# A change to a kernel

A Trainium2 kernel in Tile. Each change is traced through the code before it is run; then its result is given, and at the end why.

## The inputs

From the reference program:

~~~python
D_MODEL = 1024
BATCH = 1
SEQ = 1024
DEPTH = 2
GRID_W = 64
HEAD_DIM = 64
N_HEADS_TOTAL = D_MODEL // HEAD_DIM
GROUP_HEADS = N_HEADS_TOTAL // 4
GROUP_KV_HEADS = GROUP_HEADS // 2
GQA_GROUP = GROUP_HEADS // GROUP_KV_HEADS
MIX_WIDTH = 4 * GROUP_HEADS * HEAD_DIM
ROPE_THETA = 10000.0
NORM_EPS = 1e-6
Q_BLOCK = 128
NEG_INF = -1e30
NA_WIN_ROWS = 8
NA_WIN_COLS = 16
MLA_Q_RANK = D_MODEL // 4
MLA_KV_RANK = D_MODEL // 8
MLA_NOPE = HEAD_DIM
MLA_ROPE = HEAD_DIM // 2
MLA_V = HEAD_DIM
SW_WINDOW = 128
D_FF = 2816
CONV_W = 3
SPLIT_SIZES = (
    GROUP_HEADS * HEAD_DIM, GROUP_HEADS * HEAD_DIM, GROUP_HEADS * HEAD_DIM,
    MLA_Q_RANK, MLA_KV_RANK, MLA_ROPE,
    GROUP_HEADS * HEAD_DIM, GROUP_KV_HEADS * HEAD_DIM, GROUP_KV_HEADS * HEAD_DIM,
    GROUP_HEADS * HEAD_DIM, GROUP_KV_HEADS * HEAD_DIM, GROUP_KV_HEADS * HEAD_DIM,
)
IN_COLS = sum(SPLIT_SIZES)
kernel_name = 'hybrid_parallel_head_group_encoder'
_drawn_inputs = setup_inputs
def setup_inputs(seed: int = 0) -> dict:
    key = jax.random.key(seed)
    ks = jax.random.split(key, 20)
    f32 = jnp.float32
    def dense(k, shape, fan_in):
        return jax.random.normal(k, shape, f32) * fan_in ** -0.5
    def gain(k, n):
        return 1.0 + 0.05 * jax.random.normal(k, (DEPTH, n), f32)
    return {
        'x': jax.random.normal(ks[0], (BATCH, SEQ, D_MODEL), f32),
        'mix_pre_gain': gain(ks[1], D_MODEL),
        'w_in': dense(ks[2], (DEPTH, D_MODEL, IN_COLS), D_MODEL),
        'na_rpb': 0.1 * jax.random.normal(ks[3], (DEPTH, GROUP_HEADS, 2 * NA_WIN_ROWS - 1, 2 * NA_WIN_COLS - 1), f32),
        'mla_q_gain': gain(ks[4], MLA_Q_RANK),
        'mla_w_uq': dense(ks[5], (DEPTH, MLA_Q_RANK, GROUP_HEADS * (MLA_NOPE + MLA_ROPE)), MLA_Q_RANK),
        'mla_kv_gain': gain(ks[6], MLA_KV_RANK),
        'mla_w_ukv': dense(ks[7], (DEPTH, MLA_KV_RANK, GROUP_HEADS * (MLA_NOPE + MLA_V)), MLA_KV_RANK),
        'ax_q_gain': gain(ks[8], HEAD_DIM),
        'ax_k_gain': gain(ks[9], HEAD_DIM),
        'sw_sink': 0.5 * jax.random.normal(ks[10], (DEPTH, GROUP_HEADS), f32),
        'w_out': dense(ks[11], (DEPTH, MIX_WIDTH, D_MODEL), MIX_WIDTH),
        'mix_post_gain': gain(ks[12], D_MODEL),
        'ffn_pre_gain': gain(ks[13], D_MODEL),
        'w_up': dense(ks[14], (DEPTH, D_MODEL, 2 * D_FF), D_MODEL),
        'conv_w': dense(ks[15], (DEPTH, CONV_W, 2 * D_FF), CONV_W),
        'conv_b': 0.01 * jax.random.normal(ks[16], (DEPTH, 2 * D_FF), f32),
        'w_down': dense(ks[17], (DEPTH, D_FF, D_MODEL), D_FF),
        'ffn_post_gain': gain(ks[18], D_MODEL),
    }
def setup_inputs(seed=0):
    import zlib
    import numpy as np
    out = dict(_drawn_inputs(seed))
    spreads = {}
    factors = {'mla_q_gain': 3.096,
     'ax_q_gain': 4.402,
     'ax_k_gain': 4.307,
     'sw_sink': 8.0,
     'conv_b': 4.428}
    for name, (base, spread) in spreads.items():
        noise = np.random.default_rng([zlib.crc32(name.encode()), seed]).standard_normal(out[name].shape)
        drawn = base * np.exp(spread * noise) if base else spread * noise
        out[name] = jnp.asarray(drawn.astype(out[name].dtype))
    for name, factor in factors.items():
        out[name] = (out[name] * factor).astype(out[name].dtype)
    return out
~~~

## The kernel

This version passes the check below. Parts that the changes do not touch are left out, as marked.

~~~python
import math
from contextlib import ExitStack, nullcontext
import numpy as np
import concourse.bass as bass
import concourse.tile as tile
from concourse import mybir
from concourse._compat import with_exitstack
F32 = mybir.dt.float32
F32R = mybir.dt.float32r
AF = mybir.ActivationFunctionType
ALU = mybir.AluOpType
AX = mybir.AxisListType
PSUM = bass.MemoryType.PSUM
DRAM = bass.MemoryType.DRAM
D = 1024
S = 1024
NT = S // 128
NK = D // 128
DEPTH = 2
GRID_W = 64
D_FF = 2816
NFF = D_FF // 128
# ... lines 23 to 27 left out
C_Q = 1184
D_Q = 1696
P_A, P_B, P_BKR, P_C, P_D = 0, 6, 13, 14, 18
NPIECE = 22
def r32(ap):
    return ap.bitcast(F32)
P = dict(
# ... lines 35 to 45 left out
NP, NPT = 6, 5
class Kernel:
# ... lines 48 to 51 left out
    def rstd(self, out, mean, n=1):
        nc = self.nc
        nc.gpsimd.tensor_scalar(out=out, in0=mean, scalar1=EPS, scalar2=None, op0=ALU.add)
        return nc.gpsimd.tensor_tensor(out=out, in0=out, in1=self.mhalf.to_broadcast([128, n]), op=ALU.pow)
    def stat(self, n, name):
        return self.sm.tile([128, n], F32, tag=f"st{n}", name=name)
    def setup(self):
        nc, tc, ctx = self.nc, self.tc, self.ctx
        cp = self.cp = ctx.enter_context(tc.tile_pool(name="const", bufs=1))
        dr = self.dr = ctx.enter_context(tc.tile_pool(name="dram", bufs=1, space=DRAM))
        self.wp = ctx.enter_context(tc.tile_pool(name="wp", bufs=1))
        self.sm = ctx.enter_context(tc.tile_pool(name="small", bufs=8))
        self.big = ctx.enter_context(tc.tile_pool(name="big", bufs=1))
        self.banks = {}
        self.psp = ctx.enter_context(tc.tile_pool(name="ps", bufs=1, space=PSUM))
        self.mhalf = cp.tile([128, 1], F32, name="mhalf", tag="mhalf")
# ... lines 68 to 73 stand in the diff
        self.idr = cp.tile([128, 128], F32R, name="idr", tag="idr")
    def setup_gains(self, sp):
        nc = self.nc
        t = sp.tile([2 * DEPTH * NK, 128], F32, name="gct", tag="gct")
        for e, g in enumerate((self.mix_pre_gain, self.ffn_pre_gain)):
            nc.sync.dma_start(t[e * DEPTH * NK:(e + 1) * DEPTH * NK], g.rearrange("l (k p) -> (l k) p", p=128))
        nc.sync.dma_start(self.idf, self.c_ident)
        nc.vector.tensor_copy(self.idr, self.idf)
        n = 2 * DEPTH * NK
        ps = self.ps1([128, n], F32, "gcp")
        nc.tensor.transpose(ps, t, self.idf[:n, :n])
        nc.vector.tensor_copy(self.gcol.rearrange("p a l k -> p (a l k)"), ps)
    def setup_rest(self, sp):
# ... lines 87 to 90 left out
        self.rpb = self.dr.tile([nb + 128], F32, name="rpb", tag="rpb")
        zero = sp.tile([1, 64], F32, name="zero", tag="zero")
        nc.vector.memset(zero, 0.0)
        nc.sync.dma_start(self.rpb[0:64].unsqueeze(0), zero)
        nc.sync.dma_start(self.rpb[nb + 64:nb + 128].unsqueeze(0), zero)
        rt = sp.tile([DEPTH * 60, 2, 31], F32, name="rt", tag="rt")
        nc.sync.dma_start(rt[:, 0], self.na_rpb.rearrange("l h r c -> (l h r) c"))
        for nm, src in (("band", self.c_bandmask), ("colmask", self.c_colmask), ("rowmask", self.c_rowmask)):
            t = cp.tile(list(src.shape), F32, name=nm, tag=nm)
            nc.sync.dma_start(t, src)
            setattr(self, nm, t)
        self.cw = cp.tile([128, DEPTH, 4, 44], F32, name="cw", tag="cw")
        taps = []
        for l in range(DEPTH):
            for g in range(2):
                t = sp.tile([88, 128], F32, name="cwt", tag="cwt", bufs=2 * DEPTH)
                for e in range(2):
                    i = 2 * g + e
                    src = self.conv_w[l, i] if i < 3 else self.conv_b[l]
                    nc.sync.dma_start(t[44 * e:44 * e + 44], src.rearrange("(j p) -> j p", p=128))
# ... lines 111 to 120 left out
        return self.psp.tile(shape, dtype, tag="p1", name=name, bufs=2)
    def half(self, bank, whole=False):
        if bank not in self.banks:
            self.banks[bank] = dict(t=self.psp.tile([128, 512], F32, tag=bank, name=bank), n=0, last=None)
        b = self.banks[bank]
        if whole:
            return b["t"]
        b["n"] += 1
        return b["t"][:, b["n"] % 2 * 256:b["n"] % 2 * 256 + 256]
    def begin(self, bank):
        last = self.banks[bank]["last"] if bank else None
        return self.tc.issue_after(last.ins) if last else nullcontext()
    def through(self, bank, ins):
        if bank:
            self.banks[bank]["last"] = ins
    def ps2(self, name):
        return self.psp.tile([128, 1024], F32, tag="p2", name=name, bufs=2)
    def raw_weights(self, pieces, k0, kn, name):
        W = sum(p.shape[1] for p in pieces)
        raw = self.wp.tile([128, kn, W], F32, tag="raw", name=f"raw_{name}", bufs=2)
        c = 0
        for p in pieces:
            w = p.shape[1]
            self.nc.sync.dma_start(raw[:, :, c:c + w],
                                   p[k0 * 128:(k0 + kn) * 128, :].rearrange("(k p) c -> p k c", p=128))
            c += w
        return raw
    def split_weights(self, raw, name, pool=None, tag="whl", bufs=6, gain=None, into=None):
        nc, pool = self.nc, pool or self.wp
        if gain is not None and raw.shape[1] == NK:
            nc.gpsimd.tensor_tensor(out=raw, in0=raw, in1=gain.unsqueeze(2).to_broadcast(list(raw.shape)), op=ALU.mult)
            gain = None
        hi, lo = into or (pool.tile(list(raw.shape), F32R, tag=tag, name=f"w{e}_{name}", bufs=bufs) for e in ("hi", "lo"))
        if gain is None:
            nc.scalar.copy(hi, raw)
            nc.vector.tensor_tensor(out=lo, in0=raw, in1=r32(hi), op=ALU.subtract)
        else:
            for k in range(raw.shape[1]):
                nc.scalar.mul(hi[:, k, :], raw[:, k, :], gain[:, k:k + 1])
                nc.vector.scalar_tensor_tensor(out=lo[:, k, :], in0=raw[:, k, :], scalar=gain[:, k:k + 1],
                                               in1=r32(hi[:, k, :]), op0=ALU.mult, op1=ALU.subtract)
        return hi, lo
    def load_weights(self, pieces, k0, kn, name, *where, gain=None, into=None):
# ... lines 164 to 176 stand in the diff
        t = pool.tile([128, n], F32, tag=tag, name=name, bufs=bufs)
        self.nc.sync.dma_start(t, src.partition_broadcast(128))
        return t
    def transpose_split(self, src, hi, lo, n, tag):
        nc = self.nc
        for g in range(0, n, 4):
            m = min(4, n - g)
            pt = self.ps1([128, 4, 128], F32, f"pt_{tag}_{g}")
            for j in range(m):
                nc.tensor.transpose(pt[:, j, :], src[:, (g + j) * 128:(g + j + 1) * 128], self.idf)
            nc.scalar.copy(hi[:, g:g + m, :], pt[:, :m, :])
            nc.vector.tensor_tensor(out=lo[:, g:g + m, :], in0=pt[:, :m, :], in1=r32(hi[:, g:g + m, :]),
                                    op=ALU.subtract)
    def share(self, i, dtype, name, shape=(NK, 512)):
        return self.big.tile([128, *shape], dtype, tag=f"g{i}", name=name)
    def split_tiles(self, name):
        return [tuple(self.share(b + e, F32R, f"{name}_{b}{e}") for e in range(2)) for b in (2, 0)]
    @staticmethod
    def tok(h, t):
        return [x[:, :, (t % 4) * 128:(t % 4 + 1) * 128] for x in h[t // 4]]
    def row(self, ring, name):
        pool, tag, bufs = ring
        return pool.tile([128, D], F32, tag=tag, name=name, bufs=bufs)
    def square(self, junk, x, tag, y=None, gain=None, eng=None):
        nc = self.nc
        ms, rs = self.stat(1, f"ms_{tag}"), self.stat(1, f"rs_{tag}")
        nc.scalar.activation(junk, x, AF.Square, scale=1.0 / 32.0, accum_out=ms)
        with self.tc.issue_after(self.rstd(rs, ms).ins):
            if y is not None:
                (eng or nc.gpsimd).tensor_tensor(out=y, in0=y, in1=gain, op=ALU.mult)
        return rs
    def leave(self, xt, y, rs, dst, t):
        nc = self.nc
        nc.vector.scalar_tensor_tensor(out=xt, in0=y, scalar=rs, in1=xt, op0=ALU.mult, op1=ALU.add)
        nc.sync.dma_start(dst[t * 128:(t + 1) * 128, :], xt)
    def load_x(self, ring, src, t, name):
        xt = self.row(ring, name)
# ... lines 214 to 235 left out
    def table(self, pool, nm, n, name, tag="aux", bufs=4):
# ... lines 237 to 240 left out
    def first_proj(self, l, h):
# ... lines 242 to 250 left out
        with tc.tile_pool(name=f"lr{l}", bufs=1) as pool:
            self.ap = pool
            todo = [(i, t) for i in range(4) for t in range(NT)]
            late = []
            def window():
                i, t = todo.pop(0)
                f, nx = units[i], units[i + 1] if i < 3 else None
                bank = None if l and i == 0 and t % 3 else "ob"
# ... lines 259 to 291 left out
            for t, xt in enumerate(xts):
                xn = self.row((self.wp, "kq"[t % 2] + "s", 1), f"xn0_{t}")
                rs = self.square(xn, xt, f"h0_{t}")
# ... lines 295 to 321 left out
            def down(t):
                ps = self.ps1([128, 512], F32, f"b{l}_{t}") if t % 2 else self.half("pb", True)
                with self.begin(None if t % 2 else "pb"):
                    last = self.mm3(ps[:, :416], [([x[:, k, :] for x in self.tok(h, t)], ws[k]) for k in range(NK)])
                self.through(None if t % 2 else "pb", last)
                return ps
# ... lines 328 to 344 left out
            def up(t, c):
                ps = self.ps2(f"u{l}_{t}")
                self.mm3(ps[:, :384], [([x[:, k, :] for x in c], uq[k]) for k in range(2)])
                self.mm3(ps[:, 512:], [([x[:, 2, :] for x in c], ukv)])
                pv = ps[:, :384].rearrange("p (h c) -> p h c", c=96)
                st = pool.tile([128, 896], F32, tag="st", name=f"sb{l}_{t}", bufs=2)
                nc.scalar.mul(st[:, :256].rearrange("p (h c) -> p h c", c=64), pv[:, :, :64], B_SCALE)
                pe = pool.tile([128, 128], F32, tag="pe", name=f"pe{l}_{t}", bufs=2)
                nc.scalar.mul(pe.rearrange("p (h c) -> p h c", c=32), pv[:, :, 64:], B_SCALE)
                self.rope(pool, st[:, 256:384], pe, tab[:, :, t], 4, 1, 16, f"qpe{l}_{t}")
                nc.scalar.copy(st[:, 384:].rearrange("p (e h c) -> p e h c", e=2, c=64),
                               ps[:, 512:].rearrange("p (h e c) -> p e h c", e=2, c=64))
                self.store_z(t, P_B, st)
# ... lines 358 to 371 left out
    def proj_unit(self, l, h, kind, u):
# ... lines 373 to 380 left out
        ws = {}
        def raw(k):
            ws["raw", k] = self.raw_weights(pieces, k, 4, f"w{kind}{l}_{u}_{k}")
        def split(k):
            a, b = self.split_weights(ws["raw", k], f"w{kind}{l}_{u}_{k}", gain=self.gcol[:, 0, l, k:k + 4])
            for j in range(4):
                ws[k + j] = a[:, j, :], b[:, j, :]
        def part(ps, t, k, bank):
            with self.begin(bank if k == 0 else None):
                last = self.mm3(ps, [([x[:, k, :] for x in self.tok(h, t)], ws[k])], start=k == 0, stop=k == NK - 1)
            if k == NK - 1:
                self.through(bank, last)
        def store(t, ps):
# ... lines 394 to 401 left out
            else:
                z = pool.tile([128, 192], F32, tag="t", name=f"z{tag}", bufs=self.nt)
                c = pool.tile([128, 192], F32, tag="t", name=f"cn{tag}", bufs=self.nt)
                ms, rs = self.stat(3, f"cms{tag}"), self.stat(3, f"crs{tag}")
# ... lines 406 to 425 left out
        return dict(raw=raw, split=split, part=part, store=finish, rest=rest)
    def mix(self, l, h, x_src, x_dst):
        nc, tc = self.nc, self.tc
        with tc.tile_pool(name=f"mix{l}", bufs=1) as pool:
# ... lines 430 to 446 left out
            for i, (kind, u) in enumerate((("a", 0), ("a", 1), ("a", 2))):
# ... lines 448 to 453 left out
                for t in range(NT):
                    x = {}
                    def part(k, f=f, t=t, x=x, bank=None if i == 0 and t % 3 and t < 6 else "pb"):
                        if k == 0:
                            x["ps"] = self.half(bank) if bank else self.ps2(f"p{l}_{t}")[:, :256]
                        f["part"](x["ps"], t, k, bank)
# ... lines 460 to 463 left out
            def bias():
                self.bias = self.share(3, F32, f"bias{l}", (4, S))
            put(P["OD"] + P["OL0"] - .05, bias)
            for kind, s0, s1 in (("d", P["OD"], P["OC"]), ("c", P["OC"], P["OB"]), ("b", P["OB"], P["OE"])):
# ... lines 468 to 470 left out
                put(s0 + P["OR"], f["raw"])
                put(s0 + P["OS"], f["split"])
                todo = [(t, i) for t in range(NT) for i in range(2)]
                for x, (t, i) in enumerate(todo):
                    at = s0 + (s1 - s0) * x / len(todo)
                    put(at, lambda f=f, t=t, i=i: f["mm"](t, i))
                    put(at + P["OA"], lambda f=f, t=t, i=i: f["add"](t, i))
            t0 = 0.0
            for slot in range(-16, 4 * n):
                m = slot // 4
                kind = hs[max(m, 0)]["kind"]
                ln = P["L" + kind.upper()]
                for x, f in fill.get(slot, []):
                    self.at(t0 + x * ln, f)
                if slot >= 0:
                    self.gather(hs[m], slot % 4, t0, ln)
                for m in range(n):
                    d = int(hs[m]["kind"] in "da")
                    k = slot + 1 + d - 4 * m
                    if 0 <= k < 4:
                        self.score(hs[m], k, t0, ln)
                    k = slot + 5 + d - 4 * m
                    if 0 <= k < 4:
                        st = preps[m]
                        st = st[len(st) * k // 4:len(st) * (k + 1) // 4]
                        for j, f in enumerate(st):
                            for dt, ff in f:
                                self.at(t0 + ((P["PRA"] if hs[m]["kind"] == "a" else P["PR"]) + P["PRS"] * j / len(st)) * ln + dt, lambda ff=ff, hd=hs[m]: (ff(), hd.update(left=hd["left"] - 1)))
                for m in range(n):
                    if slot == 4 * m - dict(d=8, c=6, b=5, a=6)[hs[m]["kind"]]:
                        self.at(t0, hs[m]["load"])
                t0 += ln
            nh = self.tail(l, x_src, x_dst, t0)
            self.emit()
        return nh
    def tail(self, l, x_src, x_dst, t0):
        nc, pool = self.nc, self.ap
# ... lines 508 to 514 stand in the diff
            nc.sync.dma_start(self.post, self.mix_post_gain[l].partition_broadcast(128))
        self.at(t0 - 8.8 * ln, begin)
        for c in range(2):
            self.at(t0 - 4 * ln + 1, lambda c=c: f["load"](c))
        self.at(t0 - (64 - P["OE"]) * ln - 4, f["raw"])
        self.at(t0 - (64 - P["OE"]) * ln + 1.5, f["split"])
        self.at(t0 - 4 * ln + 1, gains)
        def tile(t, T):
            x = {}
            tag = f"{l}_{t}"
            def load():
                x["xt"] = self.load_x((self.wp, "z", 3), x_src, t, f"xo{tag}")
            def mm(i):
                f["mm"](t, i)
            def add(i):
                f["add"](t, i)
                x["y"] = self.y[t // 4][:, t % 4, :]
            def junk(name):
                return self.wp.tile([128, NT, 128], F32R, tag="qs", name=f"{name}{tag}", bufs=1).rearrange("p a b -> p (a b)")
            def ms1():
                x["rs"] = self.square(r32(junk("jk")), x["y"], f"p{tag}", x["y"], self.post, None if t == 5 else nc.vector)
            def xnew():
                self.leave(x["xt"], x["y"], x["rs"], x_dst, t)
                x["new"] = 1
            def ms2():
                assert x["new"] == 1
                x["new"] = 2
# ... lines 542 to 554 stand in the diff
                self.at(T + dt, g)
            return split
        T, Ts, splits = 0, [], []
        for t in range(NT):
            T = max(t0 - (3 - t // 2) * ln + P["T0"], T + P["TP"])
            Ts.append(T)
# ... lines 561 to 567 stand in the diff
        for _, _, f in sorted(self.events, key=lambda e: e[:2]):
            f()
    def out_group(self, l, kind):
        nc = self.nc
        ov = self.oT.rearrange("(g k p) s -> g p k s", p=128, k=2)
        g = "abcd".index(kind)
        tag = f"{kind}{l}"
        ws = {}
        def begin():
            assert all(self.ow.get((kind, i)) == 4 for i in range(2 if kind == "a" else 4))
            if kind == "d":
                self.y = [self.share(i, F32, f"y{l}_{i}", (4, S)) for i in range(2)]
            if kind == "a":
                ws["x"] = [[self.reg["K"][:, e, :] for e in range(2)], self.o1]
            else:
                if kind == "d":
                    self.o = self.share(2, F32R, f"o{l}", (2, 2, S))
                ws["x"] = [(self.o[:, k, 0], self.o[:, k, 1]) for k in range(2)]
        def load(c):
            if c == 0:
                begin()
            assert kind in "ad" or all(("bcd"["bcd".index(kind) + 1], "mm", 4 * c + t) in self.ow for t in range(4))
            cols = slice(c * 512, c * 512 + 512)
            for k, (hi, lo) in enumerate(ws["x"]):
                if kind == "a" and k == 1:
                    break
                raw = self.bias[:, 3, (c if kind == "a" else k) * 512:][:, :512]
                nc.sync.dma_start(raw, ov[g, :, k, cols])
                nc.vector.tensor_copy(hi[:, cols], raw)
                nc.gpsimd.tensor_tensor(out=lo[:, cols], in0=raw, in1=r32(hi[:, cols]), op=ALU.subtract)
        def raw():
            ws["raw"] = [self.raw_weights([self.w_out[l][:, i * 512:(i + 1) * 512]], 2 * g, 2, f"wo{tag}_{i}")
                         for i in range(2)]
        def split():
            ws["w"] = [self.split_weights(x, f"wo{tag}_{i}") for i, x in enumerate(ws["raw"])]
        def mm(t, i):
            self.ow[kind, "mm", t] = 1
            bank = None if i else "pb"
# ... lines 606 to 608 left out
            with self.begin(bank):
                last = self.mm3(ps, [([x[:, t * 128:(t + 1) * 128] for x in ws["x"][k]], [x[:, k, :] for x in ws["w"][i]])
                                     for k in range(2)])
            self.through(bank, last)
        def add(t, i):
            ps = ws["ps", t, i]
            y = self.y[t // 4][:, t % 4, i * 512:(i + 1) * 512]
            if kind == "d":
                nc.scalar.copy(y, ps)
            else:
                nc.vector.tensor_tensor(out=y, in0=y, in1=ps, op=ALU.add)
        return dict(load=load, raw=raw, split=split, mm=mm, add=add)
    def slot(self, kind, n):
        i = self.rot.get(kind, 0)
        self.rot[kind] = i + 1
        return self.reg[kind][:, i % n, :]
# ... lines 625 to 631 left out
    def prep(self, hd):
# ... lines 633 to 642 left out
        def load():
            for x in (pq, pk, pv) if new_kv else (pq,):
                self.zload(x)
            if kind == "b" and i == 0:
                assert self.zw[P_B + 2] == NT
                self.qpe = pool.tile([128, NT, 128], F32, tag="aux", name=f"qpe{tag}", bufs=4)
                nc.sync.dma_start(self.qpe, self.z[P_B + 2])
                self.kr = self.wp.tile([128, NT, 32], F32, tag="stage", name=f"kr{tag}", bufs=2)
                nc.sync.dma_start(self.kr, self.z[P_BKR, :, :, 0:32])
        hd["load"] = load
        def begin():
            s = hd["qs"] = self.wp.tile([128, NT, 128], F32R, tag="qs", name=f"qs{tag}", bufs=1)
            self.split_tok(s, self.pieces[pq][:, :, cq:cq + 64])
            hd["Q"] = self.slot("Q", 2)
            if new_kv:
                ks = hd["ks"] = self.wp.tile([128, NT, 128], F32R, tag="ks", name=f"ks{tag}", bufs=1)
                self.split_tok(ks, self.pieces[pk][:, :, ck:ck + 64])
                hd["K"] = [self.slot("K", 4) for _ in range(2)]
            else:
                hd["K"], hd["V"] = hd["prev"]["K"], hd["prev"]["V"]
                assert hd["prev"]["left"] == 0
                hd["vok"] = hd["prev"]["vok"]
            hd["ops"] = [(hd["Q"], hd["K"][0]), (hd["Q"], hd["K"][1])]
# ... lines 666 to 693 left out
        if new_kv:
            def val():
                V = hd["V"] = self.slot("V", 2).rearrange("p (t c) -> p t c", c=128)
# ... lines 697 to 706 left out
        hi, lo = order.index(0), order.index(1)
# ... lines 708 to 728 left out
        for half in range(2):
# ... lines 730 to 734 left out
        I = self.ap.tile([128, 10, 64], F32, tag="aux", name=f"bi{l}_{h}", bufs=4)
# ... lines 736 to 746 left out
    def score(self, hd, pair, t0, ln):
# ... lines 748 to 750 left out
        def tile(j, t):
# ... lines 752 to 802 left out
            def norm():
# ... lines 804 to 807 left out
                if kind == "d":
                    nc.vector.tensor_tensor(out=st["sum"], in0=st["sum"], in1=st["es"], op=ALU.add)
                    nc.vector.reciprocal(st["rr"], st["sum"])
                    if st["pd"][0].shape == x["p"].shape:
                        both = st["p"].rearrange("p (a b) -> p a b", b=512)[:, :, :n]
                        todo = [(both, st["rr"].unsqueeze(2).to_broadcast([128, 2, n]))]
                    else:
                        todo = [(p, st["rr"][:, e:e + 1].to_broadcast(list(p.shape))) for e, p in st["pd"].items()]
                else:
                    nc.vector.reciprocal(rr, st["sum"][:, j:j + 1])
                    todo = [(x["p"], rr.to_broadcast([128, n]))]
# ... lines 819 to 830 left out
    def gather(self, hd, pair, t0, ln):
# ... lines 832 to 843 left out
        both = [k for k in order if k in kts(q0) and k in kts(q0 + 1)]
# ... lines 845 to 848 left out
        rows, other = slice(0, 64), slice(64, 128)
        if late and hd["i"] == 3:
            rows, other = other, rows
        def chunk(i, t):
# ... lines 853 to 859 left out
                    nc.tensor.transpose(pt[:, j, :], st["P"][q, k], self.idf)
                x["sp"] = [pool.tile([128, 4, 128], F32R, tag="PT", name=f"PT{e}_{tag}_{i}", bufs=NPT) for e in "hl"]
            def hi():
                x["hi"] = 1
                nc.scalar.copy(x["sp"][0][:, :n], x["pt"][:, :n])
            def lo():
# ... lines 866 to 869 left out
            def pv(e):
# ... lines 871 to 875 left out
                while j < n:
# ... lines 877 to 881 left out
                    with self.begin("ob" if start else None):
                        last = nc.tensor.matmul(o[:, c:c + w * 128], hd["V"][:, k, :],
                                                x["sp"][e][:, j:j + w].rearrange("p a b -> p (a b)"),
                                                start=start, stop=stop)
                    if stop:
                        self.through("ob", last)
                    j += w
            self.at(t, tr)
            self.at(t + 0.11 * n + P["HI"], hi)
            self.at(t + 0.22 * n + P["LO"], lo)
# ... lines 892 to 897 left out
        def low():
            st["bot"] = pool.tile([128, 256], F32, tag="bot", name=f"bot_{tag}", bufs=2)
            nc.scalar.copy(st["bot"][rows], st["o"][other, :256])
        def end():
            bot, cols = st["bot"][rows], slice(pair * 256, pair * 256 + 256)
            nc.vector.tensor_tensor(out=bot, in0=st["o"][rows, :256], in1=bot, op=ALU.add)
            self.ow[kind, hd["i"]] = self.ow.get((kind, hd["i"]), 0) + 1
            self.ow[kind, hd["i"], pair] = 1
            if not late:
                nc.sync.dma_start(self.oT[head * 64:(head + 1) * 64, cols], bot)
                return
            hi, lo = (x[rows, cols] for x in self.o1)
            nc.scalar.copy(hi, bot)
# ... lines 911 to 942 stand in the diff
                else:
                    return nc.vector.tensor_tensor(out=y[t][:, cols], in0=y[t][:, cols], in1=ps, op=ALU.add)
            def product(ps, gs, ws, t, i, **flags):
                self.mm3(ps, [([x[:, t * 128:(t + 1) * 128] for x in g], [x[:, 0, i * 512:i * 512 + 512] for x in w])
# ... lines 947 to 975 stand in the diff
            def tile(t, T):
                x, tag = {}, f"f2{l}_{t}"
                fin = last and t == NT - 1
                def mm(k0, k1):
                    if k0 == 0:
                        if t % 3 < 2 and not fin:
                            ps = self.ps2(f"y{tag}")
                            x["ps"] = [ps[:, :512], ps[:, 512:]]
                            x["out"] = [(slice(0, D), ps)]
                        else:
                            x["ps"] = [self.ps1([128, 512], F32, f"y{tag}_{i}") for i in range(2)]
                            x["out"] = [(slice(i * 512, i * 512 + 512), x["ps"][i]) for i in range(2)]
                    for i in range(2):
                        product(x["ps"][i], pend[1][k0:k1], pend[2][k0:k1], t, i, start=k0 == 0, stop=k1 == 3)
                def adds():
                    for cols, ps in x["out"]:
                        added[t] = add(False, t, cols, ps)
                def junk():
                    return self.wp.tile([128, D], F32, tag="ks", name=f"jk{tag}")
                def leave():
                    x["xt"] = self.load_x((self.wp, "z", 3), x_src, t, f"xf{l}_{t}")
                    x["rs"] = self.square(junk(), y[t], f"p{tag}", y[t], gain)
                def half(i):
                    if i == 0:
                        x["xt"] = self.load_x((self.wp, "z", 3), x_src, t, f"xf{l}_{t}")
                        x["ms"], x["rs"] = self.stat(2, f"ms_{tag}"), self.stat(1, f"rs_{tag}")
                        x["yg"] = y[0]
                        x["jk"] = junk()
                    cols, ps = x["out"][i]
                    added[t] = add(False, t, cols, ps)
                    nc.scalar.activation(x["jk"][:, cols], y[t][:, cols], AF.Square, scale=1.0 / 32.0,
                                         accum_out=x["ms"][:, i:i + 1])
                    nc.vector.tensor_tensor(out=x["yg"][:, cols], in0=y[t][:, cols], in1=gain[:, cols], op=ALU.mult)
                def finish():
                    ms = x["ms"]
                    nc.gpsimd.tensor_tensor(out=ms[:, 0:1], in0=ms[:, 0:1], in1=ms[:, 1:2], op=ALU.add)
                    self.rstd(x["rs"], ms[:, 0:1])
                    for cols, _ in x["out"]:
                        xt = x["xt"][:, cols]
# ... lines 1015 to 1022 left out
                def xn():
                    nc.scalar.mul(y[t], x["xt"], x["rs"])
                def split():
                    self.transpose_split(y[t], *self.tok(nh, t), 8, tag)
# ... lines 1027 to 1041 left out
    def run(self):
# ... lines 1043 to 1045 left out
        src = self.x
        for l in range(self.depth):
# ... lines 1048 to 1051 left out
            dst = self.out if l == self.depth - 1 else self.xs[2 * l + 1]
            h = self.ffn(l, h, self.xs[2 * l], dst)
            src = dst
@with_exitstack
def encoder(ctx: ExitStack, tc: tile.TileContext, args, depth=DEPTH):
    Kernel(ctx, tc, dict(args, depth=depth)).run()
# ... lines 1058 to 1073 left out
    for nm, angs in (("mla", [_angles(t, 32)]), ("ax", [_angles(t // GRID_W, 32), _angles(t % GRID_W, 32)]),
                     ("full", [_angles(t, 64)])):
# ... lines 1076 to 1104 left out
~~~

## The check

Each version is built for the chip and then run in the instruction-level simulator with its race detector on. The run must end, and the outputs must be finite and agree with the reference within bounds. A version can fail by a data race, a semaphore race, a deadlock, NaN or inf, wrong values, a read of memory that it has not written, or a refusal by the build. The simulator fills memory that was never written with NaN and refuses most reads of bytes that still belong to an earlier tile. Tile gives a tile its slot at its first write; tiles of one tag take their slots in the order in which the code first writes them, while other ready work may be reordered; a deadlock over slots is found when the kernel is built.

## Change 1, to the kernel above

~~~diff
--- before.py
+++ after.py
@@ -68,6 +68,7 @@
         nc.vector.memset(self.mhalf, -0.5)
         self.z = dr.tile([NPIECE, 128, NT, 128], F32, name="z", tag="z")
         self.oT = dr.tile([D, S], F32, name="oT", tag="oT")
+        self.gate = dr.tile([NFF, 128, S], F32, name="gate", tag="gate")
         self.xs = [dr.tile([S, D], F32, name=f"xs{i}", tag=f"xs{i}") for i in range(2 * DEPTH - 1)]
         self.gcol = cp.tile([128, 2, DEPTH, NK], F32, name="gcol", tag="gcol")
         self.idf = cp.tile([128, 128], F32, name="idf", tag="idf")
@@ -164,13 +165,13 @@
         if gain is not None:
             gain = gain[:, k0:k0 + kn]
         return self.split_weights(self.raw_weights(pieces, k0, kn, name), name, *where, gain=gain, into=into)
-    def mm3(self, out, pairs, start=True, stop=True):
+    def mm3(self, out, pairs, start=True, stop=True, **flags):
         nc = self.nc
         n = len(pairs)
         for i, ((ah, al), (bh, bl)) in enumerate(pairs):
-            nc.tensor.matmul(out, ah, bh, start=start and i == 0, stop=False)
-            nc.tensor.matmul(out, ah, bl, start=False, stop=False)
-            last = nc.tensor.matmul(out, al, bh, start=False, stop=stop and i == n - 1)
+            nc.tensor.matmul(out, ah, bh, start=start and i == 0, stop=False, **flags)
+            nc.tensor.matmul(out, ah, bl, start=False, stop=False, **flags)
+            last = nc.tensor.matmul(out, al, bh, start=False, stop=stop and i == n - 1, **flags)
         return last
     def bcast(self, pool, src, name, tag, bufs=1):
         n = src.shape[0]
@@ -508,7 +509,7 @@
         f = self.out_group(l, "a")
         def begin():
             self.o1 = [pool.tile([128, S], F32R, tag="aux", name=f"o1{e}{l}", bufs=4) for e in "hl"]
-        nh = [None, None]
+        ops, rows = {}, {}
         ln = P["LA"]
         def gains():
             self.post = pool.tile([128, D], F32, tag="aux", name=f"post{l}", bufs=4)
@@ -542,13 +543,18 @@
                 x["rs"] = self.square(r32(junk("jf")), x["xt"], f"f{tag}")
             def xn():
                 assert x["new"] == 2
-                x["xn"] = x["y"] if t < 4 else self.row((pool, "P", NP), f"xn{tag}")
-                nc.scalar.mul(x["xn"], x["xt"], x["rs"])
+                nc.scalar.mul(x["y"], x["xt"], x["rs"])
+                rows[t] = x["y"]
             def split():
-                b = t // 4
-                if nh[b] is None:
-                    nh[b] = tuple(self.share(2 - 2 * b + e, F32R, f"f{l}_{b}{e}") for e in range(2))
-                self.transpose_split(x["xn"], *self.tok(nh, t), 8, f"f{tag}")
+                if not ops:
+                    for nm, i in (("B11", 2), ("B21", 3)):
+                        w = self.share(i, F32R, f"f{nm}{l}", (2, 4, 512))
+                        ops[nm] = w[:, 0], w[:, 1]
+                    ops["B22"] = tuple(self.wp.tile([128, 4, 512], F32R, tag=f"r{i}", name=f"fB22{i}{l}") for i in "QV")
+                for nm, c in (("B11", 0), ("B21", 512)) if t % 2 == 0 else (("B22", 512),):
+                    self.operand(ops[nm], t // 2, rows[t][:, c:c + 512], f"f{nm}{tag}")
+                if t % 2:
+                    self.token_sums(rows[t - 1], rows[t])
             self.at(max(T - 8, Ts[t - 3] + 11) if t > 2 else T - 8, load)
             for dt, g in ((0, lambda: mm(0)), (0.8, lambda: add(0)), (0.9, lambda: mm(1)), (1.7, lambda: add(1)), (P["M1"], ms1),
                           (P["X1"], xnew), (P["M2"], ms2), (P["X2"], xn)):
@@ -561,7 +567,15 @@
             splits.append(tile(t, T))
         for t, g in enumerate(splits):
             self.at(max(Ts[t] + 12, t0 + P["TS"] + t * P["TT"]) if t < 4 else Ts[7] + P["TU"] + (t - 4) * P["TT"], g)
-        return nh
+        return ops, rows
+    def operand(self, dst, i, src, tag):
+        self.transpose_split(src, *(x[:, :, i * 128:(i + 1) * 128] for x in dst), 4, tag)
+    def token_sums(self, e, o):
+        nc = self.nc
+        e0, e1, o0, o1 = e[:, :512], e[:, 512:], o[:, :512], o[:, 512:]
+        for out, a, b, op in ((o1, o1, o0, ALU.subtract), (o0, o0, e0, ALU.subtract), (e0, o1, e0, ALU.add),
+                              (e1, e1, e0, ALU.subtract)):
+            nc.gpsimd.tensor_tensor(out=out, in0=a, in1=b, op=op)
     def at(self, t, f):
         self.events.append((t, len(self.events), f))
     def emit(self):
@@ -911,32 +925,147 @@
             nc.vector.tensor_tensor(out=lo, in0=bot, in1=r32(hi), op=ALU.subtract)
         self.at(tp + P["LOW"], low)
         self.at(tp + P["END"], end)
+    def gated(self, l, ops, rows):
+        nc, tc = self.nc, self.tc
+        with tc.tile_pool(name=f"fu{l}", bufs=1, reuse_waits="tile") as pool:
+            for nm in ("T1", "T2", "T4"):
+                w = pool.tile([128, 2, 4, 512], F32R, tag=nm, name=f"f{nm}{l}")
+                ops[nm] = w[:, 0], w[:, 1]
+            w = self.wp.tile([128, 2, 4, 512], F32R, tag="rK", name=f"fT3{l}")
+            ops["T3"] = w[:, 0], w[:, 1]
+            for i in range(4):
+                e, o = rows[2 * i], rows[2 * i + 1]
+                for nm, r, c in (("T2", e, 0), ("T1", o, 0), ("T3", o, 512), ("T4", e, 512)):
+                    self.operand(ops[nm], i, r[:, c:c + 512], f"f{nm}{l}_{i}")
+            more = self.share(0, F32R, f"more0{l}", (4, 1024)), self.share(1, F32R, f"more1{l}", (2, 1024))
+            slots = [None] * 6 + [more[0][:, i] for i in range(4)] + [more[1][:, i] for i in range(2)]
+            n = [0]
+            def slot(name):
+                x = slots[n[0] % len(slots)]
+                n[0] += 1
+                return self.wp.tile([128, D], F32R, tag="whl", name=name, bufs=6) if x is None else x
+            def weights(j):
+                g, v = (self.raw_weights([self.w_up[l][:, e * D_FF + j * 128:][:, :128]], 0, NK, f"wu{l}_{j}_{e}")
+                        for e in range(2))
+                for x in (g, v):
+                    nc.gpsimd.tensor_tensor(out=x, in0=x, in1=self.gcol[:, 1, l].unsqueeze(2).to_broadcast([128, NK, 128]),
+                                            op=ALU.mult)
+                q = self.wp.tile([128, NK, 128], F32, tag="qs", name=f"sums{l}_{j}")
+                def tt(out, a, b, op):
+                    nc.gpsimd.tensor_tensor(out=out, in0=a, in1=b, op=op)
+                def split(x, nm):
+                    k = x.shape[1]
+                    if k == NK:
+                        hi, lo = (slot(f"w{nm}{e}{l}_{j}").rearrange("p (k c) -> p k c", c=128) for e in "hl")
+                    else:
+                        both = slot(f"w{nm}{l}_{j}").rearrange("p (e k c) -> p e k c", e=2, c=128)
+                        hi, lo = both[:, 0], both[:, 1]
+                    nc.scalar.copy(hi, x)
+                    nc.vector.tensor_tensor(out=lo, in0=x, in1=r32(hi), op=ALU.subtract)
+                    return hi, lo
+                a11, a12, a21, a22 = g[:, :4], g[:, 4:], v[:, :4], v[:, 4:]
+                first = split(g, "g")
+                tt(q[:, :4], a11, a21, ALU.subtract)
+                tt(a21, a21, a22, ALU.add)
+                second = split(v, "v")
+                tt(q[:, 4:], a21, a11, ALU.subtract)
+                third = split(q, "q")
+                tt(a11, a12, q[:, 4:], ALU.subtract)
+                fourth = split(a11, "s")
+                def half(x, i):
+                    return x[0][:, 4 * i:4 * i + 4], x[1][:, 4 * i:4 * i + 4]
+                return dict(P1=(half(first, 0), "B11"), P2=(half(first, 1), "B21"), P3=(fourth, "B22"),
+                            P4=(half(second, 1), "T4"), P5=(half(second, 0), "T1"), P6=(half(third, 1), "T2"),
+                            P7=(half(third, 0), "T3"))
+            def tile(j):
+                ws = weights(j)
+                xy = self.ps2(f"u{l}_{j}")
+                x, y = xy[:, :512], xy[:, 512:]
+                bank = ("ob", "pb")[j % 2]
+                z = self.half(bank, True)
+                snap = {}
+                def product(ps, nm, start=True):
+                    (ah, al), b = ws[nm]
+                    bh, bl = ops[b]
+                    w = 256 if j == 0 else 512
+                    last = None
+                    for c in range(0, 512, w):
+                        q = slice(c, c + w)
+                        with tc.issue_after(last.ins) if c else nullcontext():
+                            last = self.mm3(ps[:, q], [((ah[:, k], al[:, k]), (bh[:, k, q], bl[:, k, q])) for k in range(4)],
+                                            start=start and c == 0, skip_group_check=True)
+                    return last
+                def keep(nm, ps, i):
+                    tag, k = (("ks", 2), ("snap", 2))[i // 2]
+                    if i % 2 == 0:
+                        t = (self.wp if tag == "ks" else pool).tile([128, k, 512], F32, tag=tag, name=f"{nm}{l}_{j}")
+                        snap[tag] = t
+                    snap[nm] = snap[tag][:, i % 2]
+                    nc.scalar.copy(snap[nm], ps)
+                def part(u, o):
+                    return u.rearrange("p (i o w) -> p o i w", o=2, w=128)[:, o]
+                def four(ps):
+                    return ps.rearrange("p (i w) -> p i w", w=128)
+                def add(u, o, ps, b):
+                    nc.vector.tensor_tensor(out=part(u, o), in0=four(ps), in1=four(b), op=ALU.add)
+                def conv(u, e):
+                    c = self.row((self.wp, "z", 3), f"c{l}_{j}_{e}")
+                    ji = e * NFF + j
+                    w0, w1, w2, b = (self.cw[:, l, i, ji:ji + 1] for i in range(4))
+                    nc.scalar.activation(c, u, AF.Identity, bias=b, scale=w1)
+                    nc.vector.scalar_tensor_tensor(out=c[:, 1:], in0=u[:, :S - 1], scalar=w0, in1=c[:, 1:],
+                                                   op0=ALU.mult, op1=ALU.add)
+                    nc.vector.scalar_tensor_tensor(out=c[:, :S - 1], in0=u[:, 1:], scalar=w2, in1=c[:, :S - 1],
+                                                   op0=ALU.mult, op1=ALU.add)
+                    return c
+                def first():
+                    product(x, "P1")
+                    keep("p1", x, 0)
+                    with self.begin(bank):
+                        last = product(z, "P2")
+                    self.through(bank, last)
+                def gate():
+                    snap["ug"] = ug = self.row((self.wp, "z", 3), f"ug{l}_{j}")
+                    add(ug, 0, z, snap["p1"])
+                    product(y, "P3")
+                    keep("p3", y, 1)
+                def second():
+                    product(x, "P6", start=False)
+                    keep("q", x, 2)
+                    product(y, "P5")
+                    nc.gpsimd.tensor_tensor(out=snap["p3"], in0=snap["p3"], in1=snap["q"], op=ALU.add)
+                    add(snap["ug"], 1, y, snap["p3"])
+                    product(x, "P7", start=False)
+                    keep("r", x, 3)
+                    snap["cg"] = a = conv(snap["ug"], 0)
+                    nc.scalar.activation(a, a, AF.Gelu_apprx_tanh)
+                def third():
+                    product(x, "P4", start=False)
+                    uv = self.row((self.wp, "z", 3), f"uv{l}_{j}")
+                    add(uv, 1, y, snap["r"])
+                    nc.scalar.copy(part(uv, 0), four(x))
+                    c = conv(uv, 1)
+                    a = snap["cg"]
+                    nc.vector.tensor_tensor(out=a, in0=a, in1=c, op=ALU.mult)
+                    nc.sync.dma_start(self.gate[j], a)
+                return first, gate, second, third
+            nx = tile(0)
+            nx[0]()
+            for j in range(NFF):
+                cur, nx = nx, tile(j + 1) if j + 1 < NFF else None
+                cur[1]()
+                cur[2]()
+                if nx:
+                    nx[0]()
+                cur[3]()
     def ffn(self, l, h, x_src, x_dst):
         nc, tc = self.nc, self.tc
-        with tc.tile_pool(name=f"ff{l}", bufs=1) as pool:
+        self.gated(l, *h)
+        with tc.tile_pool(name=f"ff{l}", bufs=1, reuse_waits="tile") as pool:
             y = []
             for i, n in (("K", 4), ("Q", 2), ("V", 2)):
                 yt = self.wp.tile([128, n, D], F32, tag=f"r{i}", name=f"yf{i}{l}")
                 y += [yt[:, j, :] for j in range(n)]
-            def up(j, e):
-                c0 = e * D_FF + j * 128
-                w = self.load_weights([self.w_up[l][:, c0:c0 + 128]], 0, NK, f"wu{l}_{j}_{e}", gain=self.gcol[:, 1, l])
-                u = self.ps2(f"u{l}_{j}_{e}")
-                n, last = 256 if j == 0 else 512, None
-                for c in range(0, S, n):
-                    q = slice(c % 512, c % 512 + n)
-                    with tc.issue_after(last.ins) if c % 512 else nullcontext():
-                        last = self.mm3(u[:, c:c + n], [([x[:, k, :] for x in w], [x[:, k, q] for x in h[c // 512]])
-                                                        for k in range(NK)])
-                c = self.row((self.wp, "z", 3), f"c{l}_{j}_{e}")
-                ji = e * NFF + j
-                w0, w1, w2, b = (self.cw[:, l, i, ji:ji + 1] for i in range(4))
-                nc.scalar.activation(c, u, AF.Identity, bias=b, scale=w1)
-                nc.vector.scalar_tensor_tensor(out=c[:, 1:], in0=u[:, :S - 1], scalar=w0, in1=c[:, 1:],
-                                               op0=ALU.mult, op1=ALU.add)
-                nc.vector.scalar_tensor_tensor(out=c[:, :S - 1], in0=u[:, 1:], scalar=w2, in1=c[:, :S - 1],
-                                               op0=ALU.mult, op1=ALU.add)
-                return c
             def add(first, t, cols, ps):
                 if first:
                     nc.scalar.copy(y[t][:, cols], ps)
@@ -947,29 +1076,34 @@
                               for g, w in zip(gs, ws)], **flags)
             def down(j0, gs, ws):
                 for t in range(NT):
+                    if t % 3 < 2:
+                        ps = self.ps2(f"y{l}_{j0}_{t}")
+                        for i in range(2):
+                            product(ps[:, i * 512:i * 512 + 512], gs, ws, t, i)
+                        add(j0 == 0, t, slice(0, D), ps)
+                        continue
                     for i in range(2):
                         ps = self.ps1([128, 512], F32, f"y{l}_{j0}_{t}_{i}")
                         product(ps, gs, ws, t, i)
                         add(j0 == 0, t, slice(i * 512, i * 512 + 512), ps)
+            def load(j):
+                where = (self.wp, "whl", 6) if j < 1 else (pool, "wd", 6)
+                w = self.load_weights([self.w_down[l]], j, 1, f"wd{l}_{j}", *where)
+                raw = self.wp.tile([128, S], F32, tag="z", name=f"graw{l}_{j}", bufs=3)
+                nc.sync.dma_start(raw, self.gate[j])
+                g = self.split_weights(raw, f"g{l}_{j}", *(where if j < 1 else (pool, "g", 6)))
+                return g, w
             last = l == self.depth - 1
-            pend = None
-            j = 0
+            groups, j = [], 0
             for n in [1] + 9 * [2] + [3]:
-                j0, gs, ws = j, [], []
-                for j in range(j0, j0 + n):
-                    a, v = up(j, 0), up(j, 1)
-                    if pend:
-                        down(*pend)
-                        pend = None
-                    nc.scalar.activation(a, a, AF.Gelu_apprx_tanh)
-                    nc.vector.tensor_tensor(out=a, in0=a, in1=v, op=ALU.mult)
-                    gh, gl = (pool.tile([128, S], F32R, tag="g", name=f"g{l}_{j}_{e}", bufs=6) for e in range(2))
-                    nc.scalar.copy(gh, a)
-                    nc.vector.tensor_tensor(out=gl, in0=a, in1=r32(gh), op=ALU.subtract)
-                    gs.append((gh, gl))
-                    ws.append(self.load_weights([self.w_down[l]], j, 1, f"wd{l}_{j}", pool, "wd", 6))
-                j += 1
-                pend = (j0, gs, ws)
+                groups.append((j, n))
+                j += n
+            todo = []
+            for j0, n in groups:
+                todo.append((j0, *zip(*[load(j) for j in range(j0, j0 + n)])))
+                if len(todo) > 1:
+                    down(*todo.pop(0))
+            pend, = todo
             gain = self.bcast(self.wp, self.ffn_post_gain[l], f"g_ff{l}", "qs")
             nh = None if last else self.split_tiles(f"h{l + 1}")
             self.events, added = [], {}
~~~

### Trace

1. The hunks, in order.
 - setup: DRAM tile `gate` [22,128,1024].
 - `mm3`: passes `**flags` to each matmul.
 - `tail`: `nh` becomes dicts `ops`, `rows`. `xn` always writes `x["y"]` (tags g0, g1). `split` fills B11 (g2), B21 (g3) and B22 (rQ, rV), and calls `token_sums`.
 - New `operand` and `token_sums`.
 - New `gated`: pool `fu` (T1, T2, T4, snap), T3 in rK, weight slots in `whl` plus g0/g1, tags raw, qs, ks, z, PSUM p2, and banks ob/pb.
 - `ffn`: `up` is gone. `load` reads `gate`, and `down` may use `ps2`. Groups are loaded one ahead of `down`.

2. Token algebra. Let e hold B11|B21 and o hold B12|B22. `token_sums` runs in order: o1 = B22-B12 (T3); o0 = B12-B11 (T1); e0 = T3+B11 (T2); e1 = B21-T2 (T4 with reversed sign). Is an operand overwritten before its last use? o0 is read by the first line before the second changes it, and e0 by the second before the third. B11 and B21 were transposed at even t, B22 just before the call at odd t. `gated` takes T2 from e,0; T1 from o,0; T3 from o,512; T4 from e,512. Names match contents.

3. Weight algebra. `first=split(g)` gives A11, A12. q[:4]=A11-A21 precedes the overwrite `tt(a21, a21, a22, ALU.add)` (S1). `second` is S1, A22. q[4:]=S1-A11=S2. `fourth` is A12-S2. P1=A11·B11, P2=A12·B21, P3=S4·B22, P5=S1·T1, P6=S2·T2, P7=S3·T3, P4=A22·(B21-T2).
 Gate even = P1+P2. Gate odd = P5+P3+(P1+P6), since q is kept after P6 was added. Value even = x after P7 and P4 = P1+P6+P7+P4. Value odd = P5+r, r=P1+P6+P7. These are the four blocks of the product; the reversed T4 makes the last sign plus.
 `part` uses `(i o w)`, so token tile 2i+o receives half o, column block i, matching `operand(..., t // 2, ...)`. The gain multiplies both g and v before any sum, so linearity holds.

4. PSUM bits. x and y are separate banks of a `ps2` tile. For j=0, w=256 and `start=start and c == 0`: the second half has no start. Does it add onto stale data? The Trainium skill's PSUM page says a start clears the bits of the whole 2 KiB bank, and a matmul without it overwrites where the bit is clear. `tc.issue_after(last.ins)` keeps the c=256 matmuls behind the c=0 ones on PE. So 256:512 overwrites on its first matmul and adds after. P6, P7 and P4 on x have start=False with all bits set, so they add. `keep` reads all of x before P6 writes it, and Tile orders that pair. P5 starts y again after `keep("p3", y, 1)`; the kept copy holds P3. At j≥1 one 512-wide start covers the bank. Sums resume after a stop, for which `skip_group_check=True` is given; its definition is not printed.

5. Bank z. j=0 uses ob, j=1 pb, alternating. `first(1)` writes pb while z_0 in ob was read in `gate(0)`; j=2 returns to ob after that read. `begin` and `through` order the group behind the bank's previous one.

6. Engines. `add` has one PSUM input plus an SBUF snapshot. The GpSimd operations touch rows, raw, q, p3 and q snapshots only, all SBUF. ScalarE evacuates PSUM in `keep`. Matmul operands are F32R: ah[:, k] is [128,128], bh[:, k, q] is [128,256 or 512].

7. Weight slots. Each j takes 2+2+2+1=7 of a 12-entry ring. j=0: n=0..6, six `whl` then more0[0]. j=1: 7..13; 12 and 13 replace n=0,1, the g pair of j=0, read only by P1/P2 in `first(0)`, emitted already. j=2: 14..20 replaces 2..8: the rest of j=0 (finished in `third(0)`) and n=7,8, read in `first(1)`. In general weights(j) replaces entries 2..6 of j-2 and 0..1 of j-1. At j=21: 147..153 replaces 135..141, entries 2..6 of j=19 and 0..1 of j=20. Every reader is emitted earlier.
 more0/more1 take g0/g1 from y; the last readers of `rows` are the T transposes, emitted first.

8. Other single slots. ks: p1_j, p3_j end their reads in `second(j)`, before `first(j+1)` writes the next tile. snap: r_j is last read in `third(j)`, before `second(j+1)`. qs: q ends with `fourth`'s subtraction. raw has two buffers for g and v. p2: xy_{j+1} is first written in `first(j+1)` with xy_j live, two of two. z, three buffers: ug, cg, uv, c1; c1 needs ug's slot, whose reads end in `conv(ug)` in `second`. cg, uv and c1 are then three live; no cycle.

9. Can B22 take rQ/rV while Q or V is still needed? Its first write is at split 1, at or after t0+TS+TT; the P constants are left out. A PV read emitted later would not depend on B22, and its split holds only one of two p1 buffers, so no printed cycle forms. T3 in rK follows every `a` output matmul, because `emit` runs before `gated`. Sizes agree: rQ and rV 8 KiB, rK 16 KiB, as `yf` uses.

10. Unwritten bytes. B11, B21 and B22 receive column blocks i=0..3 from t=0..7; T tiles from the loop over four pairs. ug and uv have both parities before `conv`. `gate[j]` is written for j=0..21 by `third` before the loads; it is a Tile DRAM tile, so the read waits on the store, and layer 1's stores wait on layer 0's loads.

11. Look-ahead in `ffn`. Group sizes 1+18+3=22. j=0 uses four of six `whl`. Group 1 (j=1,2) takes four of six g and four of six wd. Group 2 is loaded before `down` of group 1: j=3 fills the six and j=4 must wait for j=1's release, whose readers are later in the code. Is this a deadlock? `down` of group 1 needs only g/wd of j=1,2, PSUM and y; none is behind j=4's tiles. j=4 holds one of two raw and one of three z buffers, which `down` does not use. Ready work can pass the blocked copies, so the matmuls run and release the slots. Last trip: 17,18 hold four, 19 two; 20 and 21 wait with two raw and two z, and `down` of 17,18 needs neither. No cycle.

12. Shapes in `load`: w is [128,1,1024], read as x[:, 0, ...]; g is [128,1024]. `zip` gives (gs, ws), which `pend[1]`, `pend[2]` slice to three. `down` with `ps2` starts each bank separately.

13. Space: `fu` is 3·16+4=52 KiB against 48 for the old `ff` tiles; the mix pool shares this region in time, and its total is left out. `reuse_waits="tile"` is not used in the printed base; its meaning is unseen.

14. Weighing. No fault follows from printed lines. The riskiest access is the group look-ahead on g/wd, closed by `down(*todo.pop(0))` needing only tiles already loaded; next is the unstarted half bank at j=0, closed by `tc.issue_after(last.ins)`. Unseen keywords and total space are the remaining doubt. The version is expected to pass.

Verdict before the run: it passes the check (chance of passing: 80 in 100).

### Result

The version passed the check.

## Why change 1 passed

A near version deadlocked:

~~~text
DeadlockException: Deadlock detected!
Tile c0_0_1_9234 (needed by I-9235, InstActivation from kernel.py::1015) is waiting for a slot of tag 'z' of pool 'wp' (bufs=3); all of that tag's slots are held by c0_0_0_9161, ug0_1_9192, uv0_0_9231.
Tile u0_3_9395 (needed by I-9442, InstMatmult from kernel.py::172) is waiting for a slot of tag 'p2' of pool 'ps' (bufs=2); all of that tag's slots are held by u0_1_9083, u0_2_9263.
Tile q0_2_9408 (needed by I-9409, InstTensorCopy from kernel.py::1004) is waiting for a slot of tag 'snap' of pool 'fu0' (bufs=1); all of that tag's slots are held by q0_1_9276.
[cut]
~~~

From that version to this one (the hunks that bear on the fault; 4 others are left out):

~~~diff
--- before.py
+++ after.py
@@ -1020,9 +1020,10 @@
                     return c
                 def first():
-                    product(x, "P1", stop=False)
+                    product(x, "P1")
                     keep("p1", x, 0)
                     with self.begin(bank):
                         last = product(z, "P2")
                     self.through(bank, last)
+                def gate():
                     snap["ug"] = ug = self.row((self.wp, "z", 3), f"ug{l}_{j}")
                     add(ug, 0, z, snap["p1"])
@@ -1048,5 +1049,5 @@
                     nc.vector.tensor_tensor(out=a, in0=a, in1=c, op=ALU.mult)
                     nc.sync.dma_start(self.gate[j], a)
-                return first, second, third
+                return first, gate, second, third
             nx = tile(0)
             nx[0]()
@@ -1054,7 +1055,8 @@
                 cur, nx = nx, tile(j + 1) if j + 1 < NFF else None
                 cur[1]()
+                cur[2]()
                 if nx:
                     nx[0]()
-                cur[2]()
+                cur[3]()
     def ffn(self, l, h, x_src, x_dst):
         nc, tc = self.nc, self.tc
~~~

A cyclic slot wait never forms in `gated`. The tag that decides it is `z` of pool `wp`, with three buffers. For one j the code first writes `ug`, the gate `c`, `uv` and the value `c`. The fourth takes the slot of `ug`, whose last reads are in `conv(snap["ug"], 0)` in `second`. That slot is free because the next `ug` is written in `gate`, called as `cur[1]()` on the next trip, after `cur[3]()` has written `uv` and the second `c`.

The near version made `ug` inside `first`, so `nx[0]()` ran it ahead of the previous `third`. Its message shows the result: `c0_0_1` waits while `c0_0_0`, `ug0_1` and `uv0_0` hold all three slots. `uv0_0` and `c0_0_0` need `c0_0_1` before their last reads. `ug0_1` needs `conv` of j=1, whose own `z` tile comes after `c0_0_1` in tag order. Splitting off `gate` removes this. The waits of `u0_3` on `p2` and `q0_2` on `snap` are likely consequences.

The rule, from the text of the check: tiles of one tag get slots in code order of first write. The build found the cycle, so that version gave no program. The simulator pass settles nothing about the chip.

The trace in hindsight. The forecast was right. Step 8 decided it: it counted `ug`, `cg`, `uv` and `c1` in three buffers, though it did not name the line that keeps the next `ug` after `third`; step 14 ranked the g/wd look-ahead above it.

Step 6 is false in "rows, raw, q, p3 and q snapshots only": GpSimd also reads `self.gcol[:, 1, l]` in `weights`. The finding survives, as `gcol` is an SBUF tile.

Steps 9, 13 and 14 leaned on left-out constants, `reuse_waits` and total space; step 4 on the undefined `skip_group_check`. The pass settles these for the build and simulator, as it does the look-ahead of step 11.

To carry over. When a software-pipelined loop calls the next trip's first stage before this trip's last stage, list every tile of each shared tag in code order of first write and check that no early tile of the next trip holds a slot the last stage still needs.
